# A change to a kernel

A Trainium2 kernel in raw Bass. Each change is traced through the code before it is run; then its result is given, and at the end why.

## The inputs

From the reference program:

~~~python
D_MODEL = 1024
BATCH = 1
SEQ = 1024
DEPTH = 1
DEC_BATCH = 8
DEC_SEQ = 1
PAST_LEN = 8192
PAGE_SIZE = 128
N_MEM = 256
CHUNK = 64
CONV_W = 4
EPS = 1e-6
GDN_HEADS = 8
GDN_DK = 128
GDN_DV = 128
GDN_QK = GDN_HEADS * GDN_DK
GDN_V = GDN_HEADS * GDN_DV
GDN_CONV_CH = 2 * GDN_QK + GDN_V
SSM_DINNER = 2 * D_MODEL
SSM_HEADDIM = 64
SSM_HEADS = SSM_DINNER // SSM_HEADDIM
SSM_GROUPS = 8
SSM_DSTATE = 128
SSM_BC = SSM_GROUPS * SSM_DSTATE
SSM_CONV_CH = SSM_DINNER + 2 * SSM_BC
X_HEADS = 4
X_HEADDIM = D_MODEL // X_HEADS
D_FF = 4 * D_MODEL
IN_SPLITS = (GDN_CONV_CH, GDN_V, GDN_HEADS, GDN_HEADS, SSM_DINNER, SSM_CONV_CH, SSM_HEADS, D_MODEL, D_MODEL)
IN_COLS = GDN_CONV_CH + GDN_V + 2 * GDN_HEADS + SSM_DINNER + SSM_CONV_CH + SSM_HEADS + 2 * D_MODEL
kernel_name = "hybrid_gdn_ssd_memxattn_step"
~~~

The reference program's inputs, by name, type and shape:

~~~text
x_prompt: float32 [1, 1024, 1024]
x_sample: float32 [8, 1, 1024]
mem_prompt: float32 [1, 256, 1024]
state_gdn_conv: float32 [1, 8, 3, 3072]
state_gdn: float32 [1, 8, 8, 128, 128]
state_ssm_conv: float32 [1, 8, 3, 4096]
state_ssm: float32 [1, 8, 32, 64, 128]
cache_mem_k: float32 [1, 8, 256, 4, 256]
cache_mem_v: float32 [1, 8, 256, 4, 256]
g_mix: float32 [1, 1024]
w_in: float32 [1, 1024, 12336]
gdn_conv_w: float32 [1, 4, 3072]
gdn_A_log: float32 [1, 8]
gdn_dt_bias: float32 [1, 8]
gdn_norm_w: float32 [1, 128]
w_gdn_up: float32 [1, 1024, 1024]
ssm_conv_w: float32 [1, 4, 4096]
ssm_conv_b: float32 [1, 4096]
ssm_dt_bias: float32 [1, 32]
ssm_A_log: float32 [1, 32]
ssm_D: float32 [1, 32]
ssm_norm_w: float32 [1, 2048]
w_ssm_up: float32 [1, 2048, 1024]
w_out: float32 [1, 1024, 1024]
g_mem: float32 [1, 1024]
w_mk: float32 [1, 1024, 1024]
w_mv: float32 [1, 1024, 1024]
g_x: float32 [1, 1024]
w_cq: float32 [1, 1024, 1024]
w_co: float32 [1, 1024, 1024]
g_ff: float32 [1, 1024]
w_ff_up: float32 [1, 1024, 4096]
w_ff_down: float32 [1, 4096, 1024]
g_final: float32 [1024]
~~~

## The kernel

This version passes the check below. Parts that the changes do not touch are left out, as marked.

~~~python
from contextlib import ExitStack
import concourse.bass as bass
from concourse import mybir
F32 = mybir.dt.float32
F32R = mybir.dt.float32r
ALU = mybir.AluOpType
ACT = mybir.ActivationFunctionType
AX_X = mybir.AxisListType.X
P = 128
def wait(eng, sem, value):
    if isinstance(value, int) and value <= 0:
        return
    eng.wait_ge(sem, value)
class Banks:
    def __init__(self, base, names):
        self.base, self.place, self.per = dict(base), {}, {b: 0 for b in base}
        nxt, ring = 0, sorted(base)
        for name in names:
            if isinstance(name, tuple):
                name, bank = name
            else:
                bank = ring[nxt % len(ring)]
                nxt += 1
            self.place[name] = (bank, self.per[bank])
            self.per[bank] += 1
    def bank(self, name):
        return self.place[name][0]
    def before(self, name, it=0):
        b, n = self.place[name]
        return self.base[b] + it * self.per[b] + n
    def after(self, name, it=0):
        b, n = self.place[name]
        return it * self.per[b] + (self.base[b] + n + 1)
    def next_base(self, iterations=1):
        return {b: self.base[b] + iterations * self.per[b] for b in self.base}
def rounded(ap):
    return ap.bitcast(F32R)
class Lane:
    def __init__(self, eng, sem):
        self.eng, self.sem, self.n = eng, sem, 0
# ... lines 41 to 49 left out
    def restart(self):
        self.settle()
        self.eng.sem_clear(self.sem)
        self.n = 0
def hybrid_step(nc, io):
    x_prompt, x_sample, mem_prompt = io["x_prompt"], io["x_sample"], io["mem_prompt"]
    T, D = x_prompt.shape[1:]
    NB = x_sample.shape[0]
    NT = T + NB
    KT = D // P
    NC = T // P
    NG = 3
    GW = NT // NG
# ... lines 63 to 68 left out
    SG_N = 8
# ... lines 70 to 85 left out
    with ExitStack() as ctx:
# ... lines 87 to 90 left out
        def sem(name):
            return ctx.enter_context(nc.semaphore(name))
# ... lines 93 to 102 left out
        ones = sb("ones", P)
        triu = sb("triu", P)
        eps = sb("eps", 1)
        VT_N = 5 * KT + SDI // P + 1
        vt = sb("vt", VT_N)
# ... lines 108 to 122 left out
        xnv = xn[:, :].rearrange("p (k t) -> p k t", k=KT)
# ... lines 124 to 126 left out
        arena = sb("arena", AR)
        cut = [0]
        def carve(cols):
            a = cut[0]
            cut[0] += cols
            assert cut[0] <= AR, cut[0]
            return arena[:, a:a + cols]
        psum = ctx.enter_context(nc.psum_tensor("psum", [P, 8, 512], F32))
        slab_loaded = [sem(f"slab_loaded{i}") for i in range(2)]
        proj_full = sem("proj_full")
        proj_taken = sem("proj_taken")
        bank_full = {b: sem(f"bank_full{b}") for b in range(3, 8)}
        bank_taken = {b: sem(f"bank_taken{b}") for b in range(3, 8)}
        phase_done = sem("phase_done")
# ... lines 141 to 144 left out
        sq_ready = sem("sq_ready")
        rn_ready = sem("rn_ready")
        raw72_done, rows_ready, rx_ready, tab_exp = (sem(n) for n in ("raw72_done", "rows_ready", "rx_ready", "tab_exp"))
        dve_to_act, act_to_dve = sem("dve_to_act"), sem("act_to_dve")
# ... lines 149 to 161 left out
        sum_taken = sem("sum_taken")
# ... lines 163 to 173 left out
        x_used = sem("x_used")
        mem_loaded, mem_stored, copies_done, gfin_loaded = (
# ... lines 176 to 189 stand in the diff
        stored = sem("stored")
        w_in = io["w_in"][0].rearrange("(k p) c -> p k c", p=P)
        v_mix, v_mem, v_x, v_ff, v_fin, v_ssm = 0, KT, 2 * KT, 3 * KT, 4 * KT, 5 * KT
        v_gdn = v_ssm + SDI // P
        cut[0] = 0
# ... lines 195 to 216 left out
        cut[0] = 0
# ... lines 218 to 244 left out
        cut[0] = KT * NT
        tgate = [carve(NT) for _ in range(2)]
        mgst = [carve(NT) for _ in range(2)]
        cut[0] = 0
# ... lines 249 to 269 left out
        cut[0] = 0
        x1 = carve(KT * NT)
        x1v = x1.rearrange("p (k t) -> p k t", k=KT)
# ... lines 273 to 279 left out
        spare = table
        M_N, XH_N = io["cache_mem_k"].shape[2], io["cache_mem_k"].shape[3]
        MT, XD = M_N // P, D // XH_N
        assert MT == 2 and XD == 2 * P and KT * P == XH_N * XD and NB == 2 * XH_N
        x_scale = float(XD) ** -0.5
        cut[0] = KT * NT
        qT = carve(KT * NT)
        at_from = cut[0]
        carve(KT * NT)
        at = overlay("at", "arena", at_from, KT * NT)
        xlow = overlay("xlow", "xn", 0, KT * NT)
        xlowv = xlow.rearrange("p (k t) -> p k t", k=KT)
        atv = at.rearrange("p (k t) -> p k t", k=KT)
        KTm = carve(KT * M_N)
# ... lines 294 to 305 stand in the diff
            at_[0] += n
            return buf[:, at_[0] - n:at_[0]]
        qtok = part(xn, cut2, D)
# ... lines 309 to 313 left out
        qrep = [spare(D), spare(D)]
        wparts = overlay("wparts", "tables", 0, 4 * KT * P)
        wh, wl = ([wparts[:, (2 * part_ + i) * KT * P:(2 * part_ + i + 1) * KT * P] for i in range(2)]
# ... lines 317 to 322 stand in the diff
        mx4, sm4, r4 = ([spare(1) for _ in range(2)] for _ in range(3))
        e4 = [spare(M_N) for _ in range(2)]
        cut[0] = KT * NT
        hA = carve(KT * NT)
        assert cut[0] == 2 * KT * NT
# ... lines 328 to 336 stand in the diff
                           + ["vt"] + [f"ct{i}" for i in range(4)]
# ... lines 338 to 363 left out
        ssm_plan = Banks(gdn_plan.next_base(GH_N), snames)
        SFILL = {"rw": 8, "tb": 8, "tx": 16, "cb": 24, "scan": 8, "fs": 8, "decode": 0, "norm": 16}
        SSTEPS = ["rw", "tb", "tx", "cb"] + [f"scan{c}" for c in range(NC)] + ["fs", "decode", "norm"]
        def sfills(step):
# ... lines 368 to 376 stand in the diff
        attn_plan = Banks(mem_plan.next_base(), anames)
        ff_plan = Banks(attn_plan.next_base(XH_N), ["fst", "fb0", "fb1", "fb2", "zst"]
# ... lines 379 to 381 left out
        W_UPB = W_SSM + 6 * SG_N
        W_OUT = W_UPB + 3 * KT
# ... lines 384 to 386 left out
        V_UPB = 3 * KT
        V_OUT = V_UPB + 3 * KT
        W_MK = W_OUT + KT
        W_MV = W_MK + KT
        W_CQ = W_MV + KT
        W_CO = W_CQ + KT
        W_FU = W_CO + KT
        FQ_N = FF // P // KT
        W_SPLIT = W_CQ
        A_MV = A_UPB + 3 * KT
        A_CQ = A_MV + KT
        A_END = A_CQ + 3 * KT
# ... lines 399 to 407 stand in the diff
        def cols(ap, c):
# ... lines 409 to 411 left out
        def spread(col, n=P):
            return col.unsqueeze(2).broadcast_to([col.shape[0], col.shape[1], n])
        def per_chunk(mat, n):
            return mat.unsqueeze(1).broadcast_to([mat.shape[0], n, mat.shape[1]])
        SETUP_ENDS = 5
        @block.sync
        def _(sp):
# ... lines 419 to 576 left out
            def square_slabs(base, w):
                wv = w.rearrange("(k p) c -> p k c", p=P)
                with sp.Fori(0, wv.shape[2] // P // 2) as pair:
                    j = pair * 2
                    for i in range(2):
                        load_slab(base, j, i, wv[:, :, bass.ds(j * P + i * P, P)])
# ... lines 583 to 589 stand in the diff
            sp.dma_start(io["p_mem_k"][0, 0].rearrange("(t p) h d -> p t (h d)", p=P), Ktok).then_inc(mem_stored, 16)
            def split_slab(base, it, k, src):
                n = base - W_SPLIT + k
                if isinstance(it, int) and it + n < 2:
                    sp.wait_ge(proj_full, 3 * (it + base + k - 1))
                else:
                    sp.wait_ge(w_split, it + (n - 1))
# ... lines 597 to 641 left out
        def _(pe):
            def hand(plan, name, it, mms):
                b = plan.bank(name)
                wait(pe, bank_taken[b], plan.before(name, it))
                for mm in mms(psum[:, b, :]):
                    last = mm
                last.then_inc(bank_full[b], 1)
            def taken(plan, name, it=0):
                pe.wait_ge(bank_taken[plan.bank(name)], plan.after(name, it))
            def stats(sq, n, bank, col=0, k=KT):
                for c in range(NC + 1):
                    a, z = token_range(c)
                    for i in range(k):
                        yield pe.matmul(bank[:, col + c:col + c + 1], sq[i][:, a:z], ones[:, 0:1],
                                        start=(i == 0), stop=(i == k - 1))
            def across(bank, rn, cs, at=0):
                for c in cs:
                    if c < NC:
                        yield pe.matmul(bank[:, (c % 4) * P:(c % 4 + 1) * P], rn(c).broadcast_to([P, P]), ident[:, :],
                                        start=True, stop=True)
                    else:
                        yield pe.matmul(bank[:, at:at + NB], rn(c).broadcast_to([P, P]), ident[:, P - NB:P],
                                        start=True, stop=True)
# ... lines 665 to 954 left out
            with pe.Fori(1, KT // 2) as pair:
                j = pair * 2
# ... lines 957 to 983 stand in the diff
                    for i in range(2):
                        pe.wait_ge(slab_loaded[(base + i) % 2], 8 * j + 16 * ((base + i) // 2 + 1))
                        pe.wait_ge(sem_, j + (count + i - 1))
                        for t in range(MT):
                            for k in range(KT):
                                mm = pe.matmul(psum[:, i, t * P:(t + 1) * P], mn[:, k, t * P:(t + 1) * P],
# ... lines 990 to 1016 stand in the diff
                            pe.matmul(out, w_hi, x_hi, start=(k == 0), stop=False)
# ... lines 1018 to 1032 stand in the diff
                                 ident[:, :]) for i in range(4)))
            G = attn_plan
            with pe.Fori(0, XH_N) as h:
# ... lines 1036 to 1045 left out
                for s in range(2):
# ... lines 1047 to 1066 left out
                    hand(G, f"os{s}", h, lambda bk, s=s: (
                        pe.matmul(bk[:, k:k + 1], vc[s][:, t, k * P:(k + 1) * P],
                                  pT8[s][:, t * XH_N + k // 2:t * XH_N + k // 2 + 1], start=(t == 0), stop=(t == MT - 1))
                        for k in range(KT) for t in range(MT)))
# ... lines 1071 to 1091 stand in the diff
                    hand(G, f"y{c}_{j}", 0, lambda bk, j=j, a=a, z=z: (
                        pe.transpose(cols(bk, i), x1v[:, 4 * j + i, a:z], ident[:, :]) for i in range(4)))
        @block.scalar
        def _(act):
            lane = Lane(act, act_step)
            def got(plan, name, it=0):
                b = plan.bank(name)
                act.wait_ge(bank_full[b], plan.after(name, it))
                return psum[:, b, :]
            def move(plan, name, it, dst, src, func=ACT.Copy, **kw):
                act.activation(dst, src(got(plan, name, it)), func, **kw).then_inc(bank_taken[plan.bank(name)], 1)
# ... lines 1103 to 1340 left out
            for s_ in (ssd_stored, stf_stored, yb_stored):
                act.wait_ge(s_, 32 * SG_N)
            act.wait_ge(srw_stored, 96 * SG_N)
            act.drain().then_inc(phase_done, 1)
            act.wait_ge(phase_done, 20)
            for i in range(2):
                merge_gate((0,), W_UPB + 3 * i, 0, 0, tgate2[i], (mg_ready, 0))
            with act.Fori(1, KT // 2) as pair:
# ... lines 1349 to 1382 stand in the diff
            with act.Fori(0, KT // 2) as pair:
                j = pair * 2
                for i in range(2):
                    for n in range(3):
                        act.wait_ge(proj_full, 3 * j + (3 * (W_CQ + i) + n + 1))
                        act.activation(qT[:, bass.ds(j * NT + (i * NT + n * GW), GW)], psum[:, n, 0:GW], ACT.Copy
                                       ).then_inc(proj_taken, 1)
# ... lines 1390 to 1392 left out
            with act.Fori(0, XH_N) as h:
                for s in range(2):
                    act.wait_ge(mx_ready, 2 * h + s + 1)
                    for i in range(2):
# ... lines 1397 to 1403 stand in the diff
                        move(G, f"qb{s}{i}", h, qrep[s][:, i * 512:(i + 1) * 512], lambda bk: bk)
                for s in range(2):
# ... lines 1406 to 1408 left out
                    move(G, f"st{s}", h, e4[s][0:XH_N, :], lambda bk: bk[0:XH_N, 0:M_N], ACT.Exp,
                         scale=x_scale, bias=mx4[s][0:XH_N, :], accum_out=sm4[s][0:XH_N, :])
                    for k in range(2):
                        act.activation(rounded(atB[:, bass.ds(h * 2 * NT + (k * NT + s * 512), 512)]),
                                       got(G, f"o{s}{k}", h), ACT.Copy).then_inc(ohi_ready, 1)
# ... lines 1414 to 1434 stand in the diff
            lane = Lane(dve, dve_step)
            def got(plan, name, it=0):
                b = plan.bank(name)
                dve.wait_ge(bank_full[b], plan.after(name, it))
                return psum[:, b, :]
            def give(plan, name, ins):
                ins.then_inc(bank_taken[plan.bank(name)], 1)
            def taken(plan, name, it=0):
                dve.wait_ge(bank_taken[plan.bank(name)], plan.after(name, it))
            def do(ins):
                lane.step(ins)
                lane.settle()
            def conv_step(y, x, col, i, bias, done):
# ... lines 1448 to 1454 left out
                ins = dve.scalar_tensor_tensor(out=y[:, T:NT], in0=col[:, i:24:3], scalar=col[:, 24 + i:25 + i],
# ... lines 1456 to 1647 left out
                give(G, "ks", dve.tensor_tensor(v8n, v8n, hs8[:, NB:2 * NB], ALU.mult))
# ... lines 1649 to 1726 left out
            def body(g, more):
# ... lines 1728 to 1835 left out
                for j, name in enumerate(("nb0", "nb1", "nb8")):
                    bk = got(G, name, g)
                    a, z = j * 512, min((j + 1) * 512, NT)
                    for q in range(2):
                        ins = dve.scalar_tensor_tensor(out=yT[q][:, a:z], in0=yT[q][:, a:z],
# ... lines 1841 to 1857 left out
            def mixed(j, i):
                m = mg[:, bass.ds(j * NT + i * NT, NT)]
                for n in range(3):
# ... lines 1861 to 1866 left out
                    dst = mg[:, bass.ds(j * NT + (i * NT + n * GW), GW)]
                    dve.tensor_tensor(dst, dst, tsum[:, c], ALU.add).then_inc(sum_taken, 1)
            mixed(0, 0)
            mixed(0, 1)
            with dve.Fori(1, KT // 2) as pair:
                j = pair * 2
                lane.restart()
# ... lines 1874 to 1930 stand in the diff
            lane.restart()
            with dve.Fori(0, XH_N) as h:
# ... lines 1933 to 1938 left out
                dve.tensor_copy(vh, Vtok[:, :, bass.ds(h * XD, XD)]).then_inc(vh_ready, 1)
                for s in range(2):
                    for i in range(2):
# ... lines 1942 to 1948 stand in the diff
                def key_products(s, t):
# ... lines 1950 to 1989 left out
                probs4(1)
# ... lines 1991 to 2022 stand in the diff
            for c in range(NC + 1):
# ... lines 2024 to 2031 left out
        def _(pool):
            lane = Lane(pool, pool_step)
            def do(ins):
                lane.step(ins)
                lane.settle()
# ... lines 2037 to 2103 left out
            def body(g):
# ... lines 2105 to 2107 left out
                for q in range(2):
                    sv = ssd[:, q * NB * P:(q + 1) * NB * P].rearrange("p (b n) -> p b n", b=NB)
                    ins = pool.tensor_tensor(sv, sv, spread(shx[:, 17 * q + NB:17 * q + 2 * NB]), ALU.mult)
                ins.then_inc(ssd_ready, 1)
            body(0)
            with pool.Fori(1, SG_N) as g:
# ... lines 2114 to 2132 stand in the diff
                pool.wait_ge(proj_full, 3 * it + 3 * (base + i - 1))
                waited()
                do(pool.tensor_scalar(rounded(wh[slot]), slab[slot][:, :], 1.0, None, ALU.mult))
                pool.tensor_tensor(rounded(wl[slot]), slab[slot][:, :], wh[slot], ALU.subtract).then_inc(w_split, 1)
            def split_all(base, first=0):
# ... lines 2138 to 2140 left out
                with pool.Fori(1, KT // 2) as pair:
                    j = pair * 2
# ... lines 2143 to 2149 stand in the diff
            with pool.Fori(0, XH_N) as h:
                for s in range(2):
# ... lines 2152 to 2157 left out
                    pool.wait_ge(bank_taken[G.bank(f"qb{s}1")], G.after(f"qb{s}1", h))
                    pool.tensor_tensor(kc[s][:, 1, :], kc[s][:, 1, :], qrep[s], ALU.mult).then_inc(kprod_ready, 1)
                lane.restart()
            pool.wait_ge(s8_ready, 2 * XH_N)
            pool.wait_ge(bank_full[G.bank("os1")], G.after("os1", XH_N - 1))
# ... lines 2163 to 2169 stand in the diff
INPUTS = ("x_prompt", "x_sample", "mem_prompt", "state_gdn_conv", "state_gdn", "state_ssm_conv", "state_ssm",
          "cache_mem_k", "cache_mem_v", "g_mix", "w_in", "gdn_conv_w", "gdn_A_log", "gdn_dt_bias", "gdn_norm_w",
# ... lines 2172 to 2184 left out
def kernel(**inputs):
# ... lines 2186 to 2190 left out
    for name in INPUTS:
        arrays[f"in_{name}_dram"] = a = np.ascontiguousarray(inputs[name])
        io[name] = nc.dram_tensor(f"in_{name}_dram", a.shape, mybir.dt.from_np(a.dtype), kind="ExternalInput").ap()
    outs = output_shapes(inputs)
    for i, (name, shape) in enumerate(outs.items()):
        io[name] = nc.dram_tensor(f"out_{i}_dram", shape, F32, kind="ExternalOutput").ap()
# ... lines 2197 to 2199 left out
~~~

## The check

Each version is built for the chip and then run in the instruction-level simulator with its race detector on. The run must end, and the outputs must be finite and agree with the reference within bounds. A version can fail by a data race, a semaphore race, a deadlock, NaN or inf, wrong values, a read of memory that it has not written, or a refusal by the build. The simulator fills memory that was never written with NaN and refuses most reads of bytes that still belong to an earlier tile. The race detector takes semaphore waits and drains, with what follows from them, as order. Queue order serves between TensorE's matmuls and transposes, except in the row-tile case below; on another engine it does not order a compute instruction's write after an earlier compute instruction's read, whatever the distance. It also counts as data races, when nothing orders them, two engines on one PSUM bank and 32-partition quadrant, reads included; two matmuls from different row tiles of one tiling mode into one bank and quadrant; and two Pool instructions in which different Q7 cores both read or both write the same 16 partitions, the cores being counted from each operand's start partition. A wait on an engine's compute instruction covers its earlier compute instructions. Most reads of SBUF or PSUM bytes last written under another tensor's name are refused, padding included.

## Change 1, to the kernel above

~~~diff
--- before.py
+++ after.py
@@ -176,14 +176,14 @@
             sem(n) for n in ("mem_loaded", "mem_stored", "copies_done", "gfin_loaded"))
         kc_loaded = [sem(f"kc_loaded{i}") for i in range(2)]
         vc_loaded = [sem(f"vc_loaded{i}") for i in range(2)]
+        xsq_ready, xacc_done, xh_ready, xl_ready = (sem(n) for n in ("xsq_ready", "xacc_done", "xh_ready", "xl_ready"))
+        xrn_ready, mrn_ready, mn_ready, q8s_ready, rnb_ready, hsq_ready = (
+            sem(n) for n in ("xrn_ready", "mrn_ready", "mn_ready", "q8s_ready", "rnb_ready", "hsq_ready"))
         q_ready, vh_ready, mx_ready, rs_ready, p_ready = (
             sem(n) for n in ("q_ready", "vh_ready", "mx_ready", "rs_ready", "p_ready"))
         kprod_ready, s8_ready, m4_ready, p4_ready = (
             sem(n) for n in ("kprod_ready", "s8_ready", "m4_ready", "p4_ready"))
         w_split = sem("w_split")
-        xt_ready = sem("xt_ready")
-        xr_ready = sem("xr_ready")
-        xs_ready = sem("xs_ready")
         hr_ready, h_ready = sem("hr_ready"), sem("h_ready")
         ohi_ready = sem("ohi_ready")
         yt_ready, y_stored = sem("yt_ready"), sem("y_stored")
@@ -294,12 +294,12 @@
         Vtok = carve(MT * D).rearrange("p (t c) -> p t c", t=MT)
         kc = [carve(MT * D).rearrange("p (t c) -> p t c", t=MT) for _ in range(2)]
         vc = [carve(MT * D).rearrange("p (t c) -> p t c", t=MT) for _ in range(2)]
-        memtok, memT, memsq = kc[0], kc[1].rearrange("p t c -> p (t c)"), vc[0].rearrange("p t c -> p (t c)")
+        memtok, memT, memsq = kc[0], kc[1].rearrange("p t c -> p (t c)"), vc[0]
+        cacc, csq = KTm[:, 0:NT], Vtok.rearrange("p t c -> p (t c)")[:, 0:NT]
         r1 = overlay("r1", "arena", KT * NT, KT * NT)
         xB, atB = at, r1
         xBv, atBv = (t.rearrange("p (k t) -> p k t", k=KT) for t in (xB, atB))
-        memTv, memsqv = (m.rearrange("p (k m) -> p k m", k=KT) for m in (memT, memsq))
-        mn = qT[:, 0:KT * M_N].rearrange("p (k m) -> p k m", k=KT)
+        mn = memT.rearrange("p (k m) -> p k m", k=KT)
         Ktok = qT[:, KT * M_N:KT * M_N + MT * D].rearrange("p (t c) -> p t c", t=MT)
         cut2 = [0]
         def part(buf, at_, n):
@@ -317,6 +317,7 @@
                   for part_ in range(2))
         tcut[0] = 4 * KT * P
         xstat, xrn, mstat, mrn = spare(9), spare(9), spare(MT), spare(MT)
+        xsc, nxs = spare(9), spare(9)
         nmx, psm, prs = ([spare(4) for _ in range(2)] for _ in range(3))
         s8 = [spare(MT * XH_N).rearrange("p (t h) -> p t h", t=MT) for _ in range(2)]
         pT8 = [spare(MT * XH_N) for _ in range(2)]
@@ -328,9 +329,14 @@
         cut[0] += KT * NT
         hB = overlay("hB", "arena", cut[0], KT * NT)
         carve(KT * NT)
+        fend = cut[0]
         gfin = carve(D)
+        carve(8)
+        facc = arena[:, fend:fend + NT]
+        rnB, fsq = carve(NT), carve(NT)
         hlow = r1
-        hlowv, hBv = (t.rearrange("p (k t) -> p k t", k=KT) for t in (hlow, hB))
+        xF, hidden = hB, at
+        hlowv, hiddenv, xFv = (t.rearrange("p (k t) -> p k t", k=KT) for t in (hlow, hidden, xF))
         ytok = arena[:, KT * NT:KT * NT + 9 * D].rearrange("p (c d) -> p c d", c=9)
         base0 = {b: 0 for b in range(3, 8)}
         setup_plan = Banks(base0, [f"xt{t}_{j}" for t in range(9) for j in range(2)]
@@ -368,9 +374,8 @@
             n = lambda s: SFILL[s.rstrip("0123456789")]
             i = SSTEPS.index(step)
             return sum(n(s) for s in SSTEPS[:i]), sum(n(s) for s in SSTEPS[:i + 1])
-        mem_plan = Banks(ssm_plan.next_base(SG_N), ["mt00", "mt01", "mt10", "mt11", "xst", "mst", "mbc",
-                                                    "xb0", "xb1", "xb2"] + [f"kt{i}" for i in range(4)]
-                         + ["qt0", "qt1"])
+        mem_plan = Banks(ssm_plan.next_base(SG_N), ["mt00", "mt01", "mt10", "mt11", "xst", "xr8"]
+                         + [f"kt{i}" for i in range(4)] + ["qt0", "qt1"])
         anames = [f"{n}{s}{i}" for s in range(2) for n in ("sc", "qb") for i in range(2)]
         for s in range(2):
             anames += [f"pt{s}0", f"pt{s}1", f"st{s}", f"o{s}0", f"o{s}1", f"pb{s}", f"os{s}"]
@@ -399,9 +404,10 @@
         V_MK = V_OUT + 3 * KT
         V_CO = V_MK + KT
         V_FU = V_CO + 3 * KT
-        V_Q = 6 * KT
+        V_Q = 3 * KT
+        A_Q = 3 * KT
         SQ_SSM, RN_SSM = KT + 3 * GH_N, 1 + 2 * GH_N
-        SQ_X, RN_X = SQ_SSM + 2 * SG_N, RN_SSM + SG_N
+        SQ_F = SQ_SSM + 2 * SG_N
         block = ctx.enter_context(nc.Block())
         def token_range(c):
             return (c * P, (c + 1) * P) if c < NC else (NT - P, NT)
@@ -583,7 +589,6 @@
             sp.wait_ge(sum_taken, V_OUT)
             sp.dma_start(memtok, mem_prompt[0].rearrange("(t p) c -> p t c", p=P)).then_inc(mem_loaded, 16)
             square_slabs(W_OUT, io["w_out"][0])
-            sp.drain().then_inc(phase_done, 1)
             square_slabs(W_MK, io["w_mk"][0])
             square_slabs(W_MV, io["w_mv"][0])
             sp.wait_ge(sum_taken, V_MK + KT)
@@ -957,27 +962,19 @@
                 up_b(j, 0, False)
                 up_b(j, 1, False)
             pe.wait_ge(sum_taken, V_OUT)
-            with pe.Fori(0, KT // 2) as pair:
-                j = pair * 2
+            def out_pair(j):
                 project(j, W_OUT, 0, 48, lambda u, n: (sum_taken, 3 * j + (V_OUT + 3 * u + n - 2)), [mgv, mgv])
-            pe.drain().then_inc(phase_done, 1)
-            pe.wait_ge(phase_done, 25)
             G = mem_plan
+            out_pair(0)
             pe.wait_ge(mem_loaded, 16)
             for t in range(MT):
                 for j in range(2):
                     hand(G, f"mt{t}{j}", 0, lambda bk, t=t, j=j: (
                         pe.transpose(cols(bk, i), memtok[:, t, (4 * j + i) * P:(4 * j + i + 1) * P], ident[:, :])
                         for i in range(4)))
-            pe.wait_ge(sq_ready, SQ_X + KT)
-            hand(G, "xst", 0, lambda bk: stats([xnv[:, k, :] for k in range(KT)], NT, bk))
-            pe.wait_ge(sq_ready, SQ_X + KT + 1)
-            hand(G, "mst", 0, lambda bk: (
-                pe.matmul(bk[:, c:c + 1], memsqv[:, k, c * P:(c + 1) * P], ones[:, 0:1], start=(k == 0),
-                          stop=(k == KT - 1)) for c in range(MT) for k in range(KT)))
-            pe.wait_ge(rn_ready, RN_X + 1)
-            hand(G, "mbc", 0, lambda bk: across(bk, lambda c: mrn[:, c:c + 1], range(MT)))
-            taken(G, "mbc")
+            with pe.Fori(1, KT // 2) as pair:
+                out_pair(pair * 2)
+            pe.wait_ge(mn_ready, 1)
             def mem_rows(base, sem_, count):
                 with pe.Fori(0, KT // 2) as pair:
                     j = pair * 2
@@ -990,27 +987,28 @@
                                                slabv[(base + i) % 2][:, k, :], start=(k == 0), stop=(k == KT - 1))
                         mm.then_inc(proj_full, 3)
             mem_rows(W_MK, sum_taken, V_MK)
-            pe.wait_ge(rn_ready, RN_X + 2)
-            for j in range(3):
-                hand(G, f"xb{j}", 0, lambda bk, j=j: across(
-                    bk, lambda c: xrn[:, c:c + 1], range(4 * j, min(4 * j + 4, NC + 1))))
+            pe.wait_ge(xacc_done, KT - 1)
+            hand(G, "xst", 0, lambda bk: stats([cacc], NT, bk, 0, 1))
             pe.wait_ge(sum_taken, V_MK + KT)
             mem_rows(W_MV, proj_taken, A_MV)
+            pe.wait_ge(xrn_ready, 1)
+            hand(G, "xr8", 0, lambda bk: across(bk, lambda c: xrn[:, c:c + 1], [NC]))
             for q in range(4):
                 hand(G, f"kt{q}", 0, lambda bk, q=q: (
                     pe.transpose(cols(bk, 2 * i + t), Ktok[:, t, (2 * q + i) * P:(2 * q + i + 1) * P], ident[:, :])
                     for i in range(2) for t in range(MT)))
-            def project3(it, base, before, hi, lo, at_group=None, late=None):
+            def project3(it, base, before, hi, lo, ready=None, late=None):
                 for u in range(2):
                     slot = (base + u) % 2
                     pe.wait_ge(w_split, it + (base - W_SPLIT + u + 1))
                     for n in range(3):
                         wait(pe, *before(u, n))
-                        if at_group is not None and u == 0:
-                            pe.wait_ge(*at_group(n))
                         for k in range(KT):
-                            if late is not None and u == 0 and n == 0 and k == KT - 1:
-                                pe.wait_ge(*late)
+                            if u == 0 and n == 0:
+                                if ready is not None:
+                                    pe.wait_ge(*ready(k))
+                                if late is not None and k == KT - 1:
+                                    pe.wait_ge(*late)
                             w_hi, w_lo = (rounded(w[slot][:, k * P:(k + 1) * P]) for w in (wh, wl))
                             x_hi, x_lo = (rounded(x[:, k, n * GW:(n + 1) * GW]) for x in (hi, lo))
                             out = psum[:, n, 0:GW]
@@ -1018,15 +1016,19 @@
                             pe.matmul(out, w_hi, x_lo, start=False, stop=False)
                             mm = pe.matmul(out, w_lo, x_hi, start=False, stop=(k == KT - 1))
                         mm.then_inc(proj_full, 1)
-            def project_all(base, before, hi, lo, at_group=None, late=None):
-                project3(0, base, lambda u, n: before(0, u, n), hi, lo, at_group, late)
-                with pe.Fori(1, KT // 2) as pair:
+            def project_all(base, before, hi, lo, ready=None, late=None, beside=()):
+                for i in range(max(1, len(beside))):
+                    project3(2 * i, base, lambda u, n: before(2 * i, u, n), hi, lo, ready if i == 0 else None,
+                             late if i == 0 else None)
+                    if beside:
+                        beside[i]()
+                with pe.Fori(max(1, len(beside)), KT // 2) as pair:
                     j = pair * 2
                     project3(j, base, lambda u, n: before(j, u, n), hi, lo)
             pe.wait_ge(proj_taken, A_CQ)
             project_all(W_CQ, lambda j, u, n: (proj_taken, 3 * j + (A_CQ + 3 * u + n - 2)), xBv, xlowv,
-                        at_group=lambda n: (xs_ready, 2 * n + 2))
-            pe.wait_ge(proj_taken, A_END)
+                        ready=lambda k: (xl_ready, k + 1))
+            pe.wait_ge(q8s_ready, 1)
             for j in range(2):
                 hand(G, f"qt{j}", 0, lambda bk, j=j: (
                     pe.transpose(bk[0:NB, i * P:(i + 1) * P], qT[:, (4 * j + i) * NT + T:(4 * j + i + 1) * NT],
@@ -1071,21 +1073,25 @@
             taken(G, "os1", XH_N - 1)
             project_all(W_CO, lambda j, u, n: (sum_taken, 3 * j + (V_CO + 3 * u + n - 2)), atBv, atv)
             G = ff_plan
-            pe.wait_ge(sq_ready, SQ_X + 2 * KT + 1)
-            hand(G, "fst", 0, lambda bk: stats([xnv[:, k, :] for k in range(KT)], NT, bk))
-            pe.wait_ge(rn_ready, RN_X + 3)
-            for j in range(3):
-                hand(G, f"fb{j}", 0, lambda bk, j=j: across(
-                    bk, lambda c: xrn[:, c:c + 1], range(4 * j, min(4 * j + 4, NC + 1))))
+            def ff_sums():
+                pe.wait_ge(xacc_done, 2 * (KT - 1))
+                hand(G, "fst", 0, lambda bk: stats([facc], NT, bk, 0, 1))
+            def ff_spread():
+                pe.wait_ge(xrn_ready, 2)
+                for j in range(3):
+                    hand(G, f"fb{j}", 0, lambda bk, j=j: across(
+                        bk, lambda c: xrn[:, c:c + 1], range(4 * j, min(4 * j + 4, NC + 1))))
             for q in range(FQ_N):
-                base, v0 = W_FU + 2 * KT * q, V_FU + V_Q * q
-                project_all(base, lambda j, u, n: (sum_taken, 3 * j + (v0 + 3 * u + n - 2)), xBv, xlowv,
-                            at_group=(lambda n: (xs_ready, 6 + 2 * n + 2)) if q == 0 else None)
+                base, v0, a0 = W_FU + 2 * KT * q, V_FU + V_Q * q, A_END + A_Q * q
+                project_all(base, lambda j, u, n: (sum_taken, v0 - 2 + n) if isinstance(j, int) and j + u == 0 else
+                            (proj_taken, 3 * j + (a0 + 3 * u + n - 2)), xFv, xlowv,
+                            ready=(lambda k: (xl_ready, KT + k + 1)) if q == 0 else None,
+                            beside=(ff_sums, ff_spread) if q == 0 else ())
                 pe.wait_ge(h_ready, KT * q + KT - 1)
-                project_all(base + KT, lambda j, u, n: (sum_taken, 3 * j + (v0 + 3 * KT + 3 * u + n - 2)), hBv, hlowv,
-                            late=(h_ready, KT * q + KT))
-            pe.wait_ge(sq_ready, SQ_X + 3 * KT + 1)
-            hand(G, "zst", 0, lambda bk: stats([xnv[:, k, :] for k in range(KT)], NT, bk))
+                project_all(base + KT, lambda j, u, n: (proj_taken, a0 + A_Q - 2 + n) if isinstance(j, int) and j + u == 0 else
+                            (sum_taken, 3 * j + (v0 + 3 * u + n - 2)), hiddenv, hlowv, late=(h_ready, KT * q + KT))
+            pe.wait_ge(xacc_done, 3 * (KT - 1))
+            hand(G, "zst", 0, lambda bk: stats([xnv[:, 0, :]], NT, bk, 0, 1))
             for c in range(NC + 1):
                 a, z = token_range(c)
                 for j in range(2):
@@ -1349,34 +1355,38 @@
                 j = pair * 2
                 for i in range(2):
                     merge_gate((9 * j,), W_UPB + 3 * i, 0, j, tgate2[i], (sum_taken, 3 * j + (V_UPB + 3 * (i - 1))))
+            G = mem_plan
+            def residual_tile(k, v0, accs, acc, sq, hi, gain):
+                act.wait_ge(sum_taken, v0 + 3 * (k + 1))
+                wait(act, xacc_done, accs + k - 1)
+                act.activation(acc if k == 0 else sq, x1v[:, k, :], ACT.Square).then_inc(xsq_ready, 1)
+                if hi is not None:
+                    act.activation(rounded(hi[:, k, :]), x1v[:, k, :], ACT.Copy, scale=vt[:, gain + k:gain + k + 1]
+                                   ).then_inc(xh_ready, 1)
             for k in range(KT):
-                act.wait_ge(sum_taken, V_OUT + 3 * (k + 1))
-                act.activation(xnv[:, k, :], x1v[:, k, :], ACT.Square).then_inc(sq_ready, 1)
-            act.drain().then_inc(phase_done, 1)
-            act.wait_ge(phase_done, 25)
-            G = mem_plan
-            for t in range(MT):
-                for j in range(2):
-                    move(G, f"mt{t}{j}", 0, memTv[:, 4 * j:4 * j + 4, t * P:(t + 1) * P],
-                         lambda bk: bk.rearrange("p (k i) -> p k i", k=4))
-            for name in ("mt00", "mt01", "mt10", "mt11"):
-                act.wait_ge(bank_taken[G.bank(name)], G.after(name))
-            act.activation(memsq, memT, ACT.Square).then_inc(sq_ready, 1)
+                residual_tile(k, V_OUT, 0, cacc, csq, xBv, v_x)
+                if k == 1:
+                    act.wait_ge(mem_loaded, 16)
+                    for t in range(MT):
+                        ins = act.activation(memsq[:, t, :], memtok[:, t, :], ACT.Square, accum_out=mstat[:, t:t + 1])
+                    ins.then_inc(act_to_dve, 1)
+                    act.wait_ge(act_to_dve, 5)
+                    act.activation(mstat, mstat, ACT.Sqrt, scale=1.0 / D, bias=eps[:, :]).then_inc(act_to_dve, 1)
             move(G, "xst", 0, xstat, lambda bk: bk[:, 0:9], ACT.Sqrt, scale=1.0 / D, bias=eps[:, :])
-            move(G, "mst", 0, mstat, lambda bk: bk[:, 0:MT], ACT.Sqrt, scale=1.0 / D, bias=eps[:, :])
-            act.wait_ge(bank_taken[G.bank("mbc")], G.after("mbc"))
+            act.wait_ge(mrn_ready, 1)
+            with act.Fori(0, KT // 2) as pair:
+                j = pair * 2
+                for i in range(2):
+                    act.wait_ge(proj_full, 3 * j + 3 * (W_MV + i + 1))
+                    for t in range(MT):
+                        ins = act.activation(Vtok[:, t, bass.ds(j * P + i * P, P)], psum[:, i, t * P:(t + 1) * P],
+                                             ACT.Copy, scale=mrn[:, t:t + 1])
+                    ins.then_inc(proj_taken, 1)
             for b in range(2):
                 act.dma_start(kc[b], io["cache_mem_k"][0, b].rearrange("(t p) h d -> p t (h d)", p=P)
                               ).then_inc(kc_loaded[b], 16)
                 act.dma_start(vc[b], io["cache_mem_v"][0, b].rearrange("(t p) h d -> p t (h d)", p=P)
                               ).then_inc(vc_loaded[b], 16)
-            with act.Fori(0, KT // 2) as pair:
-                j = pair * 2
-                for i in range(2):
-                    act.wait_ge(proj_full, 3 * j + 3 * (W_MV + i + 1))
-                    act.activation(Vtok[:, :, bass.ds(j * P + i * P, P)],
-                                   psum[:, i, 0:MT * P].rearrange("p (t c) -> p t c", t=MT), ACT.Copy
-                                   ).then_inc(proj_taken, 1)
             for q in range(4):
                 move(G, f"kt{q}", 0, KTm[:, q * 512:(q + 1) * 512], lambda bk: bk)
             act.wait_ge(mem_stored, 16)
@@ -1397,7 +1407,7 @@
                         bk = got(G, f"sc{s}{i}", h)
                         for c in range(2):
                             ins = act.activation(pr[s][:, 2 * i + c, :], bk[:, c * M_N:(c + 1) * M_N], ACT.Exp,
-                                                 scale=x_scale, bias=nmx[s][:, 2 * i + c:2 * i + c + 1],
+                                                 scale=xsc[:, 4 * s + 2 * i + c:4 * s + 2 * i + c + 1], bias=nmx[s][:, 2 * i + c:2 * i + c + 1],
                                                  accum_out=psm[s][:, 2 * i + c:2 * i + c + 1])
                         ins.then_inc(bank_taken[G.bank(f"sc{s}{i}")], 1)
                     for i in range(2):
@@ -1414,21 +1424,34 @@
                     move(G, f"pb{s}", h, pT8[s], lambda bk: bk[:, 0:MT * XH_N])
             G = ff_plan
             for k in range(KT):
-                act.wait_ge(sum_taken, V_CO + 3 * (k + 1))
-                act.activation(xnv[:, k, :], x1v[:, k, :], ACT.Square).then_inc(sq_ready, 1)
-            move(G, "fst", 0, xstat, lambda bk: bk[:, 0:9], ACT.Sqrt, scale=1.0 / D, bias=eps[:, :])
-            for q in range(FQ_N):
+                residual_tile(k, V_CO, KT - 1, facc, fsq, xFv, v_ff)
+            def relu(j, q):
+                for n in range(3):
+                    act.wait_ge(proj_full, 3 * j + (3 * (W_FU + 2 * KT * q) + n + 1))
+                    act.activation(hA[:, bass.ds(j * NT + n * GW, GW)], psum[:, n, 0:GW], ACT.Relu
+                                   ).then_inc(proj_taken, 1)
+            def high(j, q):
+                act.wait_ge(hsq_ready, j + (KT * q + 1))
+                act.activation(rounded(hidden[:, bass.ds(j * NT, NT)]), hA[:, bass.ds(j * NT, NT)], ACT.Copy
+                               ).then_inc(hr_ready, 1)
+            for j in range(4):
+                relu(j, 0)
+                if j == 1:
+                    move(G, "fst", 0, xstat, lambda bk: bk[:, 0:9], ACT.Sqrt, scale=1.0 / D, bias=eps[:, :])
+            for j in range(3):
+                move(G, f"fb{j}", 0, rnB[:, j * 512:min((j + 1) * 512, NT)],
+                     lambda bk, j=j: bk[:, 0:min(512, NT - j * 512)])
+            for j in range(4, KT):
+                relu(j, 0)
+                high(j - 4, 0)
+            for j in range(4, KT):
+                high(j, 0)
+            for q in range(1, FQ_N):
                 with act.Fori(0, KT) as j:
-                    for n in range(3):
-                        act.wait_ge(proj_full, 3 * j + (3 * (W_FU + 2 * KT * q) + n + 1))
-                        act.activation(hA[:, bass.ds(j * NT + n * GW, GW)], psum[:, n, 0:GW], ACT.Relu
-                                       ).then_inc(proj_taken, 1)
-                    act.wait_ge(sum_taken, 3 * j + (V_FU + V_Q * q + 3))
-                    act.activation(rounded(hB[:, bass.ds(j * NT, NT)]), hA[:, bass.ds(j * NT, NT)], ACT.Copy
-                                   ).then_inc(hr_ready, 1)
+                    relu(j, q)
+                    high(j, q)
             for k in range(KT):
-                act.wait_ge(sum_taken, V_FU + V_Q * FQ_N - 3 * KT + 3 * (k + 1))
-                act.activation(xnv[:, k, :], x1v[:, k, :], ACT.Square).then_inc(sq_ready, 1)
+                residual_tile(k, V_FU + V_Q * (FQ_N - 1), 2 * (KT - 1), xnv[:, 0, :], xnv[:, 1 + k % 2, :], None, 0)
             move(G, "zst", 0, xstat, lambda bk: bk[:, 0:9], ACT.Sqrt, scale=1.0 / D, bias=eps[:, :])
         @block.vector
         def _(dve):
@@ -1874,57 +1897,61 @@
                 mixed(j, 0)
                 mixed(j, 1)
             dve.wait_ge(x1_loaded, 16)
-            with dve.Fori(0, KT // 2) as pair:
-                j = pair * 2
-                for i in range(2):
-                    for n in range(3):
-                        dve.wait_ge(proj_full, 3 * j + (3 * (W_OUT + i) + n + 1))
-                        dst = x1[:, bass.ds(j * NT + (i * NT + n * GW), GW)]
-                        dve.scalar_tensor_tensor(out=dst, in0=psum[:, n, 0:GW], scalar=0.5, in1=dst,
-                                                 op0=ALU.mult, op1=ALU.add).then_inc(sum_taken, 1)
-            dve.drain().then_inc(phase_done, 1)
-            dve.wait_ge(phase_done, 25)
             lane.restart()
             G = mem_plan
-            taken(G, "mst")
-            dve.reciprocal(mrn, mstat).then_inc(rn_ready, 1)
-            dve.reciprocal(xrn, xstat).then_inc(rn_ready, 1)
-            bk = got(G, "mbc")
+            def residual_tile(k, done, acc, sq, hi, gain):
+                dve.wait_ge(xsq_ready, done // (KT - 1) * KT + k + 1)
+                if k:
+                    wait(dve, xacc_done, done + k - 1)
+                    dve.tensor_tensor(acc, acc, sq, ALU.add).then_inc(xacc_done, 1)
+                if hi is not None:
+                    dve.wait_ge(xh_ready, done // (KT - 1) * KT + k + 1)
+                    dve.scalar_tensor_tensor(out=rounded(xlowv[:, k, :]), in0=x1v[:, k, :],
+                                             scalar=vt[:, gain + k:gain + k + 1], in1=hi[:, k, :],
+                                             op0=ALU.mult, op1=ALU.subtract).then_inc(xl_ready, 1)
             for k in range(KT):
-                ins = dve.scalar_tensor_tensor(out=mn[:, k, :], in0=memTv[:, k, :], scalar=vt[:, v_mem + k:v_mem + k + 1],
-                                               in1=bk[:, 0:M_N], op0=ALU.mult, op1=ALU.mult)
-            give(G, "mbc", ins)
+                for n in range(3):
+                    dve.wait_ge(proj_full, 3 * (W_OUT + k) + n + 1)
+                    dst = x1[:, k * NT + n * GW:k * NT + (n + 1) * GW]
+                    dve.scalar_tensor_tensor(out=dst, in0=psum[:, n, 0:GW], scalar=0.5, in1=dst,
+                                             op0=ALU.mult, op1=ALU.add).then_inc(sum_taken, 1)
+                dve.wait_ge(sum_taken, V_OUT + 3 * (k + 1))
+                if k == 1:
+                    for t in range(MT):
+                        for j in range(2):
+                            bk = got(G, f"mt{t}{j}").rearrange("p (k i) -> p k i", k=4)
+                            ins = dve.tensor_tensor(mn[:, 4 * j:4 * j + 4, t * P:(t + 1) * P], bk,
+                                                    spread(vt[:, v_mem + 4 * j:v_mem + 4 * j + 4]), ALU.mult)
+                            give(G, f"mt{t}{j}", ins)
+                    for t in range(MT):
+                        for j in range(2):
+                            taken(G, f"mt{t}{j}")
+                    dve.sem_inc(mn_ready, 1)
+                if k:
+                    residual_tile(k - 1, 0, cacc, csq, xBv, v_x)
+            dve.wait_ge(act_to_dve, 6)
+            dve.reciprocal(mrn, mstat).then_inc(mrn_ready, 1)
+            residual_tile(KT - 1, 0, cacc, csq, xBv, v_x)
+            dve.wait_ge(mrn_ready, 1)
             with dve.Fori(0, KT // 2) as pair:
                 j = pair * 2
                 for i in range(2):
                     dve.wait_ge(proj_full, 3 * j + 3 * (W_MK + i + 1))
-                    dve.tensor_copy(Ktok[:, :, bass.ds(j * P + i * P, P)],
-                                    psum[:, i, 0:MT * P].rearrange("p (t c) -> p t c", t=MT)).then_inc(sum_taken, 1)
-            def normed(plan, name, v):
-                for j in range(3):
-                    bk = got(plan, f"{name}{j}")
-                    a, z = j * 512, min((j + 1) * 512, NT)
-                    for k in range(KT):
-                        ins = dve.scalar_tensor_tensor(out=xnv[:, k, a:z], in0=x1v[:, k, a:z],
-                                                       scalar=vt[:, v + k:v + k + 1], in1=bk[:, 0:z - a],
-                                                       op0=ALU.mult, op1=ALU.mult)
-                        if k == KT // 2 - 1:
-                            ins.then_inc(xt_ready, 1)
-                        if k == KT - 1:
-                            give(plan, f"{name}{j}", ins)
-                        if j and k in (0, KT // 2):
-                            low_part(j - 1, k // (KT // 2))
-                for i in range(2):
-                    low_part(2, i)
-            def low_part(j, i):
-                norms[0] += 1
-                dve.wait_ge(xr_ready, norms[0])
-                a, z = j * 512, min((j + 1) * 512, NT)
-                ks = slice(i * KT // 2, (i + 1) * KT // 2)
-                dve.tensor_tensor(rounded(xlowv[:, ks, a:z]), xnv[:, ks, a:z], xBv[:, ks, a:z], ALU.subtract
-                                  ).then_inc(xs_ready, 1)
-            norms = [0]
-            normed(G, "xb", v_x)
+                    for t in range(MT):
+                        ins = dve.tensor_scalar(Ktok[:, t, bass.ds(j * P + i * P, P)], psum[:, i, t * P:(t + 1) * P],
+                                                mrn[:, t:t + 1], None, ALU.mult)
+                    ins.then_inc(sum_taken, 1)
+            taken(G, "xst")
+            dve.reciprocal(xrn, xstat).then_inc(xrn_ready, 1)
+            dve.wait_ge(xrn_ready, 1)
+            dve.tensor_scalar(xsc, xrn, x_scale, None, ALU.mult)
+            do(dve.tensor_scalar(nxs, xrn, -x_scale, None, ALU.mult))
+            bk = got(G, "xr8")
+            dve.wait_ge(proj_taken, A_END)
+            q8 = qT.rearrange("p (k t) -> p k t", k=KT)[:, :, T:NT]
+            give(G, "xr8", dve.tensor_tensor(q8, q8, per_chunk(bk[:, 0:NB], KT), ALU.mult))
+            taken(G, "xr8")
+            dve.sem_inc(q8s_ready, 1)
             for name in ("qt0", "qt1"):
                 taken(G, name)
             G = attn_plan
@@ -1942,7 +1969,7 @@
                         bk = got(G, f"sc{s}{i}", h)
                         do(dve.tensor_reduce(nmx[s][:, 2 * i:2 * i + 2], bk.rearrange("p (c m) -> p c m", c=2),
                                              AX_X, ALU.max))
-                    dve.tensor_scalar(nmx[s], nmx[s], -x_scale, None, ALU.mult).then_inc(mx_ready, 1)
+                    dve.tensor_tensor(nmx[s], nmx[s], nxs[:, 4 * s:4 * s + 4], ALU.mult).then_inc(mx_ready, 1)
                 for s in range(2):
                     taken(G, f"sc{s}1", h)
                     dve.reciprocal(prs[s], psm[s]).then_inc(rs_ready, 1)
@@ -1991,32 +2018,57 @@
                 low_output(1)
                 out4(1)
                 lane.restart()
-            with dve.Fori(0, KT // 2) as pair:
-                j = pair * 2
-                for i in range(2):
-                    for n in range(3):
-                        dve.wait_ge(proj_full, 3 * j + (3 * (W_CO + i) + n + 1))
-                        dst = x1[:, bass.ds(j * NT + (i * NT + n * GW), GW)]
-                        dve.tensor_tensor(dst, dst, psum[:, n, 0:GW], ALU.add).then_inc(sum_taken, 1)
             G = ff_plan
+            def added(k, wbase):
+                for n in range(3):
+                    dve.wait_ge(proj_full, 3 * (wbase + k) + n + 1)
+                    dst = x1[:, k * NT + n * GW:k * NT + (n + 1) * GW]
+                    dve.tensor_tensor(dst, dst, psum[:, n, 0:GW], ALU.add).then_inc(sum_taken, 1)
+            for k in range(KT):
+                added(k, W_CO)
+                dve.wait_ge(sum_taken, V_CO + 3 * (k + 1))
+                if k:
+                    residual_tile(k - 1, KT - 1, facc, fsq, xFv, v_ff)
+            residual_tile(KT - 1, KT - 1, facc, fsq, xFv, v_ff)
             taken(G, "fst")
-            dve.reciprocal(xrn, xstat).then_inc(rn_ready, 1)
-            normed(G, "fb", v_ff)
+            dve.reciprocal(xrn, xstat).then_inc(xrn_ready, 1)
+            for j in range(3):
+                taken(G, f"fb{j}")
+            def square(j, q):
+                dve.wait_ge(proj_taken, 3 * j + (A_END + A_Q * q + 3))
+                tile = hA[:, bass.ds(j * NT, NT)]
+                do(dve.tensor_tensor(tile, tile, rnB, ALU.mult))
+                dve.tensor_tensor(tile, tile, tile, ALU.mult).then_inc(hsq_ready, 1)
+            def low(j, q):
+                dve.wait_ge(hr_ready, j + (KT * q + 1))
+                tile = bass.ds(j * NT, NT)
+                dve.tensor_tensor(rounded(hlow[:, tile]), hA[:, tile], hidden[:, tile], ALU.subtract
+                                  ).then_inc(h_ready, 1)
             for q in range(FQ_N):
-                with dve.Fori(0, KT) as j:
-                    for n in range(3):
-                        dve.wait_ge(proj_taken, 3 * j + (A_END + 3 * KT * q + n + 1))
-                        hidden = hA[:, bass.ds(j * NT + n * GW, GW)]
-                        dve.tensor_tensor(hidden, hidden, psum[:, n, 0:GW], ALU.mult).then_inc(sum_taken, 1)
-                    dve.wait_ge(hr_ready, j + (KT * q + 1))
-                    tile = bass.ds(j * NT, NT)
-                    dve.tensor_tensor(rounded(hlow[:, tile]), hA[:, tile], hB[:, tile], ALU.subtract
-                                      ).then_inc(h_ready, 1)
-                with dve.Fori(0, KT) as j:
-                    for n in range(3):
-                        dve.wait_ge(proj_full, 3 * j + (3 * (W_FU + 2 * KT * q + KT) + n + 1))
-                        dst = x1[:, bass.ds(j * NT + n * GW, GW)]
-                        dve.tensor_tensor(dst, dst, psum[:, n, 0:GW], ALU.add).then_inc(sum_taken, 1)
+                if q == 0:
+                    for j in range(KT):
+                        square(j, q)
+                        if j:
+                            low(j - 1, q)
+                    low(KT - 1, q)
+                else:
+                    lane.restart()
+                    with dve.Fori(0, KT) as j:
+                        square(j, q)
+                        low(j, q)
+                        lane.restart()
+                if q < FQ_N - 1:
+                    with dve.Fori(0, KT) as j:
+                        for n in range(3):
+                            dve.wait_ge(proj_full, 3 * j + (3 * (W_FU + 2 * KT * q + KT) + n + 1))
+                            dst = x1[:, bass.ds(j * NT + n * GW, GW)]
+                            dve.tensor_tensor(dst, dst, psum[:, n, 0:GW], ALU.add).then_inc(sum_taken, 1)
+                else:
+                    for k in range(KT):
+                        added(k, W_FU + 2 * KT * q + KT)
+                        if k:
+                            residual_tile(k - 1, 2 * (KT - 1), xnv[:, 0, :], xnv[:, 1 + (k - 1) % 2, :], None, 0)
+                    residual_tile(KT - 1, 2 * (KT - 1), xnv[:, 0, :], xnv[:, 1 + (KT - 1) % 2, :], None, 0)
             taken(G, "zst")
             do(dve.reciprocal(xrn, xstat))
             dve.wait_ge(gfin_loaded, 16)
@@ -2114,19 +2166,6 @@
                 body(g)
             pool.drain().then_inc(phase_done, 1)
             pool.wait_ge(phase_done, 20)
-            pool.drain().then_inc(phase_done, 1)
-            pool.wait_ge(phase_done, 25)
-            def high_part(plan, name):
-                for j in range(3):
-                    a, z = j * 512, min((j + 1) * 512, NT)
-                    for i in range(2):
-                        if i == 0:
-                            pool.wait_ge(xt_ready, (0 if name == "xb" else 3) + j + 1)
-                        else:
-                            pool.wait_ge(bank_taken[plan.bank(f"{name}{j}")], plan.after(f"{name}{j}"))
-                        ks = slice(i * KT // 2, (i + 1) * KT // 2)
-                        pool.tensor_scalar(rounded(xBv[:, ks, a:z]), xnv[:, ks, a:z], 1.0, None, ALU.mult
-                                           ).then_inc(xr_ready, 1)
             def split(base, it, i):
                 slot = i % 2
                 pool.wait_ge(slab_loaded[slot], 8 * it + (16 * ((base + i) // 2) + 16))
@@ -2143,7 +2182,6 @@
                     for i in range(2):
                         split(base, j, i)
                     lane.restart()
-            high_part(mem_plan, "xb")
             split_all(W_CQ)
             G = attn_plan
             lane.restart()
@@ -2163,7 +2201,6 @@
             split_all(W_CO)
             for i in range(2):
                 split(W_FU, 0, i)
-            high_part(ff_plan, "fb")
             for q in range(FQ_N):
                 split_all(W_FU + 2 * KT * q, first=1 if q == 0 else 0)
                 split_all(W_FU + 2 * KT * q + KT)
~~~

### Trace

1. Hunks in order.
- Semaphores: `xsq_ready`, `xacc_done`, `xh_ready`, `xl_ready`, `xrn_ready`, `mrn_ready`, `mn_ready`, `q8s_ready`, `rnb_ready`, `hsq_ready` added; `xt/xr/xs_ready` removed.
- Layout: `mn` moves from `qT` to `kc[1]`; `cacc` in `KTm`, `csq` in `Vtok`, `memsq` in `vc[0]`; `xsc`, `nxs` added; `facc`, `rnB`, `fsq` after `fend`; `xF` = `hB`, `hidden` = `at`.
- Plans: `mst`, `mbc`, `xb*` dropped, `xr8` added; `V_Q`, `A_Q` = 24.
- All engines: the `phase_done` 25 barrier is removed.
- PE: out projection peeled, `mt*` after pair 0, waits per k, `beside`.
- ACT, DVE: running square sums, unnormalised projections, scale applied later. Pool: `high_part` removed.

2. Sizes: NT=1032, KT*NT=8256, GW=344. `x1` is [0,8256), `qT`/`hA`/`r1` [8256,16512), `at` [16512,24768), `KTm` from 24768, `Vtok` 26816, `kc` 28864 and 30912, `vc` 32960 and 35008, to 37056. `hB` is [24768,33024), `fend`=33024, `gfin` to 34048, `carve(8)` to 34056, `rnB` to 35088, `fsq` to 36120. That is below the 37056 already carved, so the assert holds. `facc` = [33024,34056) lies on `gfin` and the 8 extra columns.

3. Barrier: sp, PE, ACT, DVE and Pool each lose one drain, five in all, and four lose the wait for 25. No half remains in printed lines. Does an early write meet a live buffer? ACT writes `xB` tile 0 after `sum_taken` V_OUT+3, so the merge's DVE work is finished and `project` is still reading `mgv`. The line placing `mg` is left out. It cannot lie on `x1` (being accumulated), on `memtok` (loaded before the old barrier) or on `xn` (squares went there before the old barrier). `mn` and `Ktok` used to sit in `qT` behind the barrier; now `mn` has left `qT`, and `Ktok` is written only after `proj_full` of W_MK, which covers the earlier out matmuls. That fits `mg` lying on `qT`; printed lines give no conflict.

4. Memory norm. `mt00..mt11` take banks 3,4,5,6, `xst` 7, `xr8` 3, `kt0..3` 4,5,6,7, `qt0,1` 3,4. Each has one taker: DVE for mt and `xr8`, ACT for `xst` and kt. DVE at k=1 needs only tiles 0 and 1, both in `out_pair(0)`, and PE hands mt straight after, so no cycle. `taken` precedes `dve.sem_inc(mn_ready, 1)`, so completion is covered.

5. `mstat`: two Square activations with `accum_out`, the last raising `act_to_dve`, then `act.wait_ge(act_to_dve, 5)`, Sqrt, and DVE waits 6. This needs a prior total of 4; those lines are left out. `mrn` then scales token rows of K and V, one per partition, which is the right axis since `mn` carries only the gain.

6. Square sum, round 1. ACT k=0 writes `cacc`, k=1 `csq` (wait value 0 skipped), k=2 waits `xacc_done` 1, DVE's add of tile 1. DVE k=2 waits `xacc_done` 1 on its own add. At k=7 ACT waits 6. PE waits 7 for `xst`. Round 2 starts at 7, with `7//7*8+k+1` = 9..16 on `xsq_ready`; round 3 at 14 gives 17..24. Counts agree.

7. Reuse: does ACT overwrite `csq` by its V copy too soon? ACT passes `xst` first, which follows all seven adds. `KTm` is overwritten at `kt0`, behind PE's read of `cacc`. The `kc`/`vc` DMAs come after the V loop, whose last `proj_full` covers PE's reads of `memtok` and `mn`; `memsq` was waited at 5. All closed.

8. Queries. Scores are scaled by `xsc[:, 4*s+2*i+c]`, chunks 0..7, partition = token; `nxs` gives the negative maximum. Decode columns: `xr8` holds the spread in columns 0..7, and `q8` is multiplied after `proj_taken` A_END. `q8s_ready` follows `taken(G, "xr8")`, so PE's dropped A_END wait is carried by DVE. PE issued `xr8` before W_CQ, so DVE's wait cannot block it.

9. Pool: may `split_all(W_CQ)` write `wparts` too early? `proj_full` ≥ 3*(W_CQ-1) puts it behind W_MV and, through `sum_taken`, the merge. Closed.

10. FF PSUM waits. q=0 tile 0 waits `sum_taken` V_FU-2+n; tile 1 n=0 waits `proj_taken` A_END+1, relu(0)'s first third. Second half, tile 0 waits a0+24-2+n, its last relus; tile 1 n=0 waits v0+1. For q=1, v0=V_FU+24, matching 24 adds per q. The last round's ACT wait is V_FU+72+3(k+1). Closed.

11. FF order, q=0. PE: tiles 0,1, `fst`, tiles 2,3, fb0..2, tiles 4..7. ACT: relu 0,1, `fst`, relu 2,3, fb moves, then relu 4, high 0 and so on. DVE: `fst` taken, reciprocal, fb taken, square 0, square 1, low 0, square 2. high(0) needs square(0), whose relu is done; low(0) needs high(0), which follows relu(4); PE tile 4 needs only relu(3). Square 7 needs relu 7, before high 3 in ACT, and low 5 needs high 5 afterwards, which needs square 5. No cycle.

12. FF data. `square` gives (rn·relu)², equal to the normalised square as rn is positive. `do` separates its two writes. `hlow` lies on `hA`, but `low` is elementwise and follows `hr_ready`; relu of the next q follows PE's reads through `proj_full`. `hidden` is written and read under `at`, `xF` under `hB`. `rnB` is complete when `taken` of fb0..2 passes; fb2 has 8 columns, matching 1024..1031.

13. `facc` against the `gfin` load: the DMA's wait is left out. The load would have to follow `fst`; printed lines show no earlier one. The final sum in `xnv[:,0]` uses alternating `xnv[1+k%2]` with matching indices, after all reads of `xlow`. In the q≥1 loops `lane.restart()` closes each trip.

14. Nothing printed fails. The riskiest new accesses are `facc` on `gfin`'s bytes, with the load's wait unseen, and `xB` written without the barrier, closed for the merge by `act.wait_ge(sum_taken, v0 + 3 * (k + 1))`. The reuse under `csq` and `cacc` closes on `xst`. The forecast is a pass, with the unseen `act_to_dve` count and `gfin` wait as the remaining doubt.

Verdict before the run: it passes the check (chance of passing: 73 in 100).

### Result

The version passed the check. It also gave the right result on a Trainium2 chip.

## Why change 1 passed

A near version deadlocked:

~~~text
DeadlockException: Deadlock detected!
simulate(): machine quiescent with 40 timeline(s) still parked — deadlock:
  core 0 I-13547: parked on SemWait { wait: SyncWait { sync_type: semaphore, id: 116, ant_name: Some("dve_step"), wait_mode: sem_ge_imm, wait_value: Some(8), wait_reg: None }, receive_overhead_ns: 11 }
  core 0 I-14365: parked on SemWait { wait: SyncWait { sync_type: semaphore, id: 102, ant_name: Some("proj_full"), wait_mode: sem_ge_reg, wait_value: None, wait_reg: Some("Pool_tmp_14362") }, receive_overhead_ns: 8 }
[cut]
~~~

From that version to this one:

~~~diff
--- before.py
+++ after.py
@@ -2053,8 +2053,9 @@
                     low(KT - 1, q)
                 else:
+                    lane.restart()
                     with dve.Fori(0, KT) as j:
-                        lane.restart()
                         square(j, q)
                         low(j, q)
+                        lane.restart()
                 if q < FQ_N - 1:
                     with dve.Fori(0, KT) as j:
~~~

`do` in `square` advances the DVE lane once per call. The q = 0 branch is unrolled, so its eight `square` calls leave `dve_step` and `lane.n` at 8. For q ≥ 1 the body of `with dve.Fori(0, KT) as j:` is emitted once, with whatever count the lane holds then fixed in its waits.

Here `lane.restart()` before the loop settles at 8 and clears. Each trip then starts at zero, steps once, and the closing `lane.restart()` settles at 1 and clears. Every trip meets the same values.

The near version had no restart before the loop and put it first in the body. Its `settle` was emitted with 8. The first trip meets 8 from the q = 0 squares and clears; its one step leaves 1. The second trip waits for 8 for ever. This is the parked wait in the message: `dve_step`, `Some(8)`. With DVE stopped, its `hsq_ready` increments stop, ACT stops in `high` and raises `proj_taken` no further, PE follows, and the Pool wait on `proj_full` is likely the split behind it.

The rule comes from the code: a wait emitted in a runtime loop with a constant count, not one computed from the loop value, keeps that count while the semaphore is cleared each trip. The body of `settle` is left out; the 8 in the message fits it.

The trace in hindsight. The forecast was right, but step 13 touches the decisive place only with "`lane.restart()` closes each trip". It neither counts the 8 steps left by q = 0 nor names the restart before the loop, which the closing restart needs.

Step 9 is false: "`proj_full` ≥ 3*(W_CQ-1) puts it behind W_MV". At three per tile and W_CQ = W_MV + KT, that value is met after seven of the eight W_MV tiles; the merge is still covered.

The other recounted numbers hold: `fsq` ends at 36120, the banks, `xacc_done` 7, 14 and 21, and V_FU+72.

Steps 3, 5 and 13 rested on left-out lines: the place of `mg`, the prior 4 on `act_to_dve`, the `gfin` wait. The pass settles all three for the simulator; the correct chip result agrees.

To carry over. When an unrolled stage steps a counted semaphore lane before a runtime loop uses that lane, check that the lane is settled and cleared before the loop and again within each trip, or that each trip clears it once and leaves the count that it had on entering the loop, so that the count fixed in the body holds on the second trip as on the first.
